# A change to a kernel

A Trainium2 kernel in raw Bass. Each change is traced through the code before it is run; then its result is given, and at the end why.

## The inputs

From the reference program:

~~~python
D_MODEL = 1024
BATCH = 1
SEQ = 256
DEPTH = 2
GRID_W = 64
SSM_WIDTH = D_MODEL
SSM_GROUP = 16
SSM_GROUPS = SSM_WIDTH // SSM_GROUP
SSM_STATE = 64
SSM_DIRS = 2
LOG_STEP_MIN = math.log(1e-3)
LOG_STEP_MAX = math.log(1e-1)
N_HEADS = 16
N_KV_HEADS = 4
HEAD_DIM = D_MODEL // N_HEADS
Q_PER_KV = N_HEADS // N_KV_HEADS
ROPE_AXIS_DIM = HEAD_DIM // 2
ROPE_THETA = 10000.0
ATTN_BLOCK = 128
QKV_WIDTH = (N_HEADS + 2 * N_KV_HEADS) * HEAD_DIM
D_FF = ((8 * D_MODEL // 3 + 127) // 128) * 128
N_EXPERTS = 8
TOP_K = 2
D_FF_EXPERT = 7 * D_MODEL // 2
N_EVEN = (DEPTH + 1) // 2
N_ODD = DEPTH // 2
NORM_EPS = 1e-6
kernel_name = "hybrid_s5_axial_gqa_moe_encoder"
~~~

The reference program's inputs, by name, type and shape:

~~~text
x: float32 [1, 256, 1024]
norm_gains: float32 [2, 4, 1024]
ssm_w_in: float32 [1, 1024, 1024]
ssm_lambda_re: float32 [1, 2, 64, 64]
ssm_lambda_im: float32 [1, 2, 64, 64]
ssm_log_step: float32 [1, 2, 64]
ssm_b_re: float32 [1, 2, 64, 64, 16]
ssm_b_im: float32 [1, 2, 64, 64, 16]
ssm_c_re: float32 [1, 2, 64, 16, 64]
ssm_c_im: float32 [1, 2, 64, 16, 64]
ssm_d: float32 [1, 1024]
ssm_w_glu: float32 [1, 1024, 1024]
ssm_w_out: float32 [1, 1024, 1024]
ffn_w_gate: float32 [1, 1024, 2816]
ffn_w_up: float32 [1, 1024, 2816]
ffn_w_down: float32 [1, 2816, 1024]
attn_w_qkv: float32 [1, 1024, 1536]
attn_q_gain: float32 [1, 64]
attn_k_gain: float32 [1, 64]
attn_w_out: float32 [1, 1024, 1024]
moe_w_router: float32 [1, 1024, 8]
moe_w_gate: float32 [1, 8, 1024, 3584]
moe_w_up: float32 [1, 8, 1024, 3584]
moe_w_down: float32 [1, 8, 3584, 1024]
~~~

## The kernel

This version passes the check below. Parts that the changes do not touch are left out, as marked.

~~~python
import concourse.bass as bass
from concourse import mybir
from contextlib import ExitStack
WIDE = (144, 256)
def hybrid_trunk(nc, x_in, norm_gains, ssm_w_in, ssm_lambda_re, ssm_lambda_im, ssm_log_step,
                 ssm_b_re, ssm_b_im, ssm_c_re, ssm_c_im, ssm_d, ssm_w_glu, ssm_w_out,
                 ffn_w_gate, ffn_w_up, ffn_w_down, attn_w_qkv, attn_q_gain, attn_k_gain,
                 attn_w_out, moe_w_router, moe_w_gate, moe_w_up, moe_w_down,
                 rope_cos, rope_sin, out, stop=99):
    f32, i32 = mybir.dt.float32, mybir.dt.int32
    ALU, ACT, AX = mybir.AluOpType, mybir.ActivationFunctionType, mybir.AxisListType
    MUL, ADD, SUB = ALU.mult, ALU.add, ALU.subtract
    P = 128
    SEQ, D = x_in.shape[1], x_in.shape[2]
    NT, KD = SEQ // P, D // P
    DIRS, GROUPS, ST = ssm_lambda_re.shape[1:]
    GC = D // GROUPS
    CH = P // GC
    NC = SEQ // CH
    GP = GROUPS // 2
    DG = DIRS * GP
    NPOW = CH + 1
    SB = 4
    NB = DG // SB
    EPS = 1e-6
    IW = 256
    ITEM = KD * IW
    SLOTS = 21
    FF_STEPS = ffn_w_gate.shape[2] // IW
    EXP, EFF = moe_w_gate.shape[1], moe_w_gate.shape[3]
    EX_STEPS = EFF // IW
    HALF = EX_STEPS // 2
    QKV = attn_w_qkv.shape[2]
    NH, HD = D // attn_q_gain.shape[1], attn_q_gain.shape[1]
    NKV = (QKV // HD - NH) // 2
    HPK = NH // NKV
    QK = NH + NKV
    assert HALF * 3 == SLOTS and EX_STEPS == 2 * HALF and CH * GC == P and NC * CH == SEQ
    ctx = ExitStack()
    with ctx:
        def sb(name, shape, dt=f32):
            return ctx.enter_context(nc.sbuf_tensor(name, shape, dt))
        sems = {}
        def sg(name):
            if name not in sems:
                sems[name] = ctx.enter_context(nc.semaphore(name))
            return sems[name]
        BIGW = 53056
        big = sb("big", [P, BIGW])
        cnt_i = sb("cnt_i", [1, EXP], i32)
        ps = ctx.enter_context(nc.psum_tensor("ps", [P, 8, 512], f32))
        x_scr = nc.dram_tensor("x_scr", (P, NT * D), f32, kind="Internal").ap()
        k_scr = nc.dram_tensor("k_scr", (GROUPS, GC, 15 * GC), f32, kind="Internal").ap()
        def at(off, *shape):
            n = 1
            for s in shape:
                n *= s
            assert off + n <= BIGW
            v = big[:, off:off + n]
            if len(shape) == 1:
                return v
            names = "abcd"[:len(shape)]
            return v.rearrange(f"p ({' '.join(names)}) -> p {' '.join(names)}",
                               **{names[i]: shape[i] for i in range(len(shape) - 1)})
        TOP = BIGW - 448
        ident = at(TOP, P)
        gcol = at(TOP + 128, 64)
        ssq = at(TOP + 192, 2)
# ... lines 69 to 74 left out
        def slot(n):
            return at((n % SLOTS) * ITEM, KD, IW)
        def slot_down(n):
            return at((n % SLOTS) * ITEM, 2, D)
        RA, RDS, RC, REZ, RB = 0, 8192, 20480, 28672, 36864
# ... lines 80 to 93 left out
        S_ = at(RDS + 4128, 2, DG, NC)
# ... lines 95 to 97 left out
        def tmp(n):
            assert n < 27
            return at(RDS + 10528 + 64 * n, DG)
# ... lines 101 to 142 left out
        UNITS = NT * NH // 2
# ... lines 144 to 174 left out
        SEL_AT = 3
        CHUNKS = EFF // P
        EI = 3 * EX_STEPS
        block = ctx.enter_context(nc.Block())
        w_in_v = [w[0].rearrange("(k p) n -> p k n", p=P) for w in (ssm_w_in, ssm_w_glu, ssm_w_out)]
        def cols(w, j):
            return w.rearrange("(k p) n -> p k n", p=P)[:, :, j * IW:(j + 1) * IW]
        def rows(w, j):
            return w[j * IW:(j + 1) * IW, :].rearrange("(f p) n -> p f n", p=P)
# ... lines 184 to 186 left out
        ITEM_QKV = len(items)
        items += [cols(attn_w_qkv[0], j) for j in range(QKV // IW)]
        ITEM_WO = len(items)
        items += [cols(attn_w_out[0], j) for j in range(D // IW)]
        ITEM_MOE = len(items)
        full = [f"item_in_slot{n}" for n in range(SLOTS)]
        def item_full(n):
            return sg(full[n % SLOTS]), 16 * (n // SLOTS + 1)
        TR_BANKS = ((0, 1, 2, 3), (4, 5, 6, 7), (0, 1, 6, 7), (0, 1, 2, 3))
        Q_BANKS, K_BANKS = (0, 1, 2, 6), (7, 3)
        def item_read(n):
            if n == ITEM_QKV - 1:
                return sg("mix_done"), 2 * NT
            if n >= ITEM_WO:
                return sg("mix_done"), 3 * NT
            if n < ITEM_QKV:
                return sg("gu_done" if n % 3 < 2 else "down_done"), 2 * (n // 3) + 2
            return sg("proj_done"), NT
        def moe_item_full(e, m):
            n = ITEM_MOE + m
            return sg(full[n % SLOTS]), 16 * (n // SLOTS + 1) + 32 * e
        @block.sync
        def _(sp):
# ... lines 210 to 234 left out
            for hf in range(2):
# ... lines 236 to 243 left out
                else:
                    sp.wait_ge(sg("y_state"), NB)
                for s in range(CH):
                    sp.dma_start(toe[hf][GC * s:GC * (s + 1), :, :],
# ... lines 248 to 276 left out
            def moe_item(e, m):
                j, kind = divmod(m, 3)
                js = slice(j * IW, (j + 1) * IW)
                if kind < 2:
                    w = (moe_w_gate, moe_w_up)[kind][0, bass.ds(e, 1), :, js].rearrange("e (k p) n -> p (e k) n", p=P)
                    dst = slot(ITEM_MOE + m)
                else:
                    w = moe_w_down[0, bass.ds(e, 1), js, :].rearrange("e (f p) n -> p (e f) n", p=P)
                    dst = slot_down(ITEM_MOE + m)
                sp.dma_start(dst, w).then_inc(sg(full[(ITEM_MOE + m) % SLOTS]), 16)
            def moe_wait_read(e, m):
                prev = m - SLOTS + (EI if m < SLOTS else 0)
                expert = e - 1 if m < SLOTS else e
                sp.wait_ge(sg("moe_gu" if prev % 3 < 2 else "moe_down"), CHUNKS * expert + 2 * (prev // 3) + 2)
# ... lines 291 to 327 left out
        def _(pool):
            step = [0]
            def link(ins):
                step[0] += 1
                ins.then_inc(sg("pool_step"), 1)
                pool.wait_ge(sg("pool_step"), step[0])
            link(pool.memset(ident[:, :], 0.0))
            pool.affine_select(out=ident[:, :], in_=ident[:, :], compare_op=ALU.not_equal, fill=1.0,
                               base=0, pattern=[[-1, P]], channel_multiplier=1).then_inc(sg("ident_ready"), 1)
            pool.memset(bbar[:, :, DG, :], 0.0).then_inc(sg("bbar_pad"), 1)
            link(pool.memset(nhalf[:, :], -0.5))
            def rstd_of(n):
                for t in range(NT):
                    pool.wait_ge(sg("ms_ready"), NT * n + t + 1)
                    pool.tensor_tensor(rstd[:, t:t + 1], msq[:, t:t + 1], nhalf[:, 0:1], ALU.pow).then_inc(sg("rstd_ready"), 1)
            def rstd_pair(n):
                for t in range(NT):
                    for i in range(2):
                        pool.wait_ge(sg("ms_ready"), NT * n + 2 * t + i + 1)
                        pool.tensor_tensor(rstd[:, t:t + 1], msq[:, t:t + 1], nhalf[:, 0:1], ALU.pow).then_inc(sg("rstd_ready"), 1)
            rstd_of(0)
            pool.wait_ge(sg("bbar_ready"), 1)
            for b in range(NB):
                d, q = divmod(b, NB // 2)
                s = slice(SB * b, SB * (b + 1))
                pt = pd[:, :, 1:NPOW, s] if d == 0 else pw[:, :, 0:CH, s]
                if b >= 2:
                    pool.wait_ge(sg("wt_ready"), b - 1)
                for i, (bi, ti) in enumerate(((0, 1), (1, 0))):
                    pool.tensor_tensor(ptmp[b % 2][i][:, 0:SB * P].rearrange("p (g s i) -> p g s i", g=SB, s=CH),
                                       bbar[:, bi, s, :].unsqueeze(2).to_broadcast([P, SB, CH, GC]),
                                       pt[:, ti].rearrange("p s g -> p g s").unsqueeze(3).to_broadcast([P, SB, CH, GC]),
                                       MUL).then_inc(sg("wt_pool"), 1)
                if b >= NB - 8:
                    if b == NB - 8:
                        pool.wait_ge(sg("uc_tr"), 4)
                    z = b - (NB - 8)
                    pool.memset(xbd.rearrange("p r g a c -> p (r g a c)")[:, z * 1024:(z + 1) * 1024], 0.0).then_inc(sg("xbd_zero"), 1)
            for b in range(NB):
                d, q = divmod(b, NB // 2)
                s = slice(SB * b, SB * (b + 1))
                pt = pw[:, :, :, s] if d == 0 else pd[:, :, :, s]
                pool.wait_ge(sg("wt_ready"), NB - 1 + b) if b < 2 else pool.wait_ge(sg("v_ready"), b - 1)
                for i, (ci, ti) in enumerate(((0, 1), (1, 0))):
                    pool.tensor_tensor(ptmp[b % 2][i].rearrange("p (g s i) -> p g s i", g=SB, s=NPOW),
                                       cP[:, ci, s, :].unsqueeze(2).to_broadcast([P, SB, NPOW, GC]),
                                       pt[:, ti].rearrange("p s g -> p g s").unsqueeze(3).to_broadcast([P, SB, NPOW, GC]),
                                       MUL).then_inc(sg("v_pool"), 1)
            rstd_pair(1)
# ... lines 377 to 406 left out
        def _(act):
            step = [0]
            def link(ins):
                step[0] += 1
                ins.then_inc(sg("act_step"), 1)
                act.wait_ge(sg("act_step"), step[0])
            def nat_sq(t, src):
                return nat[:, t, :] if len(src.shape) == 2 else nat[:, t, :].rearrange("p (a b) -> p a b", a=2)
            def sum_squares(t, src):
                act.activation(nat_sq(t, src), src, ACT.Square, accum_out=ssq[:, t:t + 1]).then_inc(sg("ssq_ready"), 1)
            def norm_sums(n, bank):
                for t in range(NT):
                    act.wait_ge(sg("mix_done"), NT * n + t + 1)
                    sum_squares(t, ps[:, bank + 2 * t:bank + 2 * t + 2, :])
                    act.wait_ge(sg("x_done"), NT * n + t + 1)
                    sum_squares(t, x[:, t, :])
            def hT_half(n, gain):
                for b in (0, 2):
                    act.wait_ge(sg("tr_ready"), 4 * n + b + 1)
                    for k in (2 * b, 2 * b + 1):
                        ins = act.activation(hT[:, k, :], ps[:, TR_BANKS[n][b], (k % 2) * SEQ:(k % 2 + 1) * SEQ], ACT.Copy,
                                             scale=1.0 if gain is None else gcol[:, gain * 8 + k:gain * 8 + k + 1])
                    ins.then_inc(sg("hT_ready"), 1)
# ... lines 430 to 449 left out
            for i in range(2):
                act.wait_ge(sg("bc_tr"), 2 * i + 2)
                bank = 5 if i == 0 else 6
                for h in range(2):
                    act.activation(bP[:, i, :, 8 * h:8 * h + 8].rearrange("p g s -> p s g"),
                                   ps[:, 5 + h, :].rearrange("p (s g) -> p s g", g=DG), ACT.Copy).then_inc(sg("bc_out"), 1)
            for i in range(2):
                act.wait_ge(sg("bc_tr"), 4 + 2 * i + 2)
                for h in range(2):
                    act.activation(cP[:, i, :, 8 * h:8 * h + 8].rearrange("p g s -> p s g"),
                                   ps[:, 5 + h, :].rearrange("p (s g) -> p s g", g=DG), ACT.Copy).then_inc(sg("bc_out"), 1)
            act.wait_ge(sg("u_tok_in"), 16 * NT * CH)
            act.wait_ge(sg("bc_tr"), 8)
            act.activation(u_grp[0:NC].rearrange("p g s i -> p s g i"),
                           u_tok[0:NC].rearrange("p s (g i) -> p s g i", i=GC), ACT.Copy).then_inc(sg("u_grp_ready"), 1)
            for b in range(4):
                act.wait_ge(sg("uc_tr"), b + 1)
                act.activation(uc[:, 16 * b:16 * b + 16, :].rearrange("p g c -> p (g c)"), ps[:, b, :], ACT.Copy).then_inc(sg("uc_ready"), 1)
            for b in range(NB):
                if b >= 2:
                    act.wait_ge(sg("s_mm"), b - 1)
# ... lines 471 to 474 left out
                if b >= 1:
                    act.wait_ge(sg("s_mm"), b)
                    act.activation(S_[:, :, SB * (b - 1):SB * b, :].rearrange("p r g c -> p r (g c)"),
                                   ps[:, 4 + (b - 1) % 2, 0:256].rearrange("p (r x) -> p r x", r=2), ACT.Copy).then_inc(sg("s_out"), 1)
            act.wait_ge(sg("s_mm"), NB)
            act.activation(S_[:, :, SB * (NB - 1):SB * NB, :].rearrange("p r g c -> p r (g c)"),
                           ps[:, 4 + (NB - 1) % 2, 0:256].rearrange("p (r x) -> p r x", r=2), ACT.Copy).then_inc(sg("s_out"), 1)
            def states_placed(d):
                g = slice(GP * d, GP * (d + 1))
                for r in range(2):
                    act.wait_ge(sg("x_nat"), 2 * d + r + 1)
                    for a in range(2):
                        h = slice(64 * a, 64 * a + 64)
                        act.activation(xbd[h, r, g, a, 1:NC], zz[h, r, g, 0:NC - 1], ACT.Copy).then_inc(sg("x_ready"), 1)
            act.wait_ge(sg("xbd_zero"), 8)
            states_placed(0)
            for b in range(NB):
                d, q = divmod(b, NB // 2)
                act.wait_ge(sg("k_mm"), b + 1)
                lo = CH - 1 if d == 0 else 0
# ... lines 495 to 500 left out
                if d == 1:
                    ins = act.activation(kzero[:, :, q, :],
                                         ps[:, 4 + 2 * (b % 2):6 + 2 * (b % 2), (CH - 1) * GC:CH * GC], ACT.Copy)
                ins.then_inc(sg("k_out"), 1)
                if b == NB // 2 - 1:
                    states_placed(1)
            for b in range(5):
# ... lines 508 to 565 left out
            def gathered(e, other, count):
                for b in (0, 2):
                    act.wait_ge(sg("gather_mm"), 4 * e + b + 1)
                    ins = act.activation(xg[:, 2 * b:2 * b + 2, :], ps[:, b, :].rearrange("p (k n) -> p k n", k=2), ACT.Copy)
                    if b == 2:
                        ins.then_inc(sg("xg_ready"), 2)
                    else:
                        ins.then_inc(sg(other), count)
            def selection_transposed(e):
                act.wait_ge(sg("selg_tr"), e + 1)
                act.activation(sel_gT.rearrange("p a b n -> p (a b n)"), ps[:, 6, :], ACT.Copy).then_inc(sg("selgT_ready"), 1)
# ... lines 577 to 621 left out
        def _(dve):
            step = [0]
            def link(ins):
                step[0] += 1
                ins.then_inc(sg("dve_step"), 1)
                dve.wait_ge(sg("dve_step"), step[0])
            def tt(o, a, b, op):
                link(dve.tensor_tensor(o, a, b, op))
            def mean_square(n, t):
                dve.wait_ge(sg("ssq_ready"), n + 1)
                dve.tensor_scalar(msq[:, t:t + 1], ssq[:, t:t + 1], 1.0 / D, EPS, MUL, ADD).then_inc(sg("ms_ready"), 1)
                dve.wait_ge(sg("rstd_ready"), n + 1)
            def pre_norm(n, t, gain_row=None):
                mean_square(n, t)
                if gain_row is None:
                    dve.tensor_scalar(nat[:, t, :], x[:, t, :], rstd[:, t:t + 1], None, MUL).then_inc(sg("nat_ready"), 1)
                else:
                    dve.scalar_tensor_tensor(nat[:, t, :], x[:, t, :], rstd[:, t:t + 1], gain_row, MUL, MUL).then_inc(sg("nat_ready"), 1)
            def norms(n, bank, gain_row=None):
                for t in range(NT):
                    mean_square(NT + 2 * NT * n + 2 * t, t)
                    dve.wait_ge(sg("post_gain_in"), 16 * (n + 1))
                    link(dve.scalar_tensor_tensor(nat[:, t, :], ps[:, bank + 2 * t:bank + 2 * t + 2, :].rearrange("p a b -> p (a b)"),
                                                  rstd[:, t:t + 1], post_gain[:, :], MUL, MUL))
                    dve.tensor_tensor(x[:, t, :], x[:, t, :], nat[:, t, :], ADD).then_inc(sg("x_done"), 1)
                    dve.wait_ge(sg("x_done"), NT * n + t + 1)
                    pre_norm(NT + 2 * NT * n + 2 * t + 1, t, gain_row)
            def hT_half(n, gain):
                for b in (1, 3):
                    dve.wait_ge(sg("tr_ready"), 4 * n + b + 1)
                    for k in (2 * b, 2 * b + 1):
                        ins = dve.tensor_scalar(hT[:, k, :], ps[:, TR_BANKS[n][b], (k % 2) * SEQ:(k % 2 + 1) * SEQ],
                                                1.0 if gain is None else gcol[:, gain * 8 + k:gain * 8 + k + 1], None, MUL)
                    ins.then_inc(sg("hT_ready"), 1)
            dve.wait_ge(sg("lam_in"), 48)
            dve.tensor_copy(raw_l[0:DG, 2, :].rearrange("g (a p) -> g a p", a=2),
                            raw_s[0:DG, :].unsqueeze(2).to_broadcast([DG, 2, ST])).then_inc(sg("lstep_spread"), 1)
            for t in range(NT):
                pre_norm(t, t)
            dve.wait_ge(sg("gain_in"), 32)
            dve.tensor_copy(raw_dx[0:GROUPS, :, :], raw_d[0:GROUPS, :].unsqueeze(1).to_broadcast([GROUPS, CH, GC])).then_inc(sg("d_spread"), 1)
            lr, li, st, ea, mag, rs, rc_, sn, cs = (tmp(i) for i in range(9))
            dve.wait_ge(sg("lam_tr"), 1)
# ... lines 665 to 670 left out
            MAGIC = 12582912.0
# ... lines 672 to 675 left out
            PI = 3.1415925
# ... lines 677 to 687 left out
            def cmul(o_re, o_im, a, b, shape, t1, t2):
                tt(t1, a[0], b[0], MUL)
                tt(t2, a[1], b[1], MUL)
                link(dve.tensor_tensor(o_re, t1, t2, SUB))
                tt(t1, a[0], b[1], MUL)
                tt(t2, a[1], b[0], MUL)
                link(dve.tensor_tensor(o_im, t1, t2, ADD))
# ... lines 695 to 736 left out
            while n < NC:
                bb = [v.unsqueeze(2).to_broadcast([P, DG, n]) for v in cur]
                t1 = at(REZ + 4096, DG, n)
                t2 = at(REZ + 4096 + 1024, DG, n)
# ... lines 741 to 745 left out
                n *= 2
            dve.wait_ge(sg("bc_out"), 4)
            m1 = at(REZ + 4096, DG, GC)
            m2 = at(REZ + 4096 + 1024, DG, GC)
            qb = [v.unsqueeze(2).to_broadcast([P, DG, GC]) for v in (qr, qi)]
            tt(m1, bP[:, 0], qb[0], MUL)
            tt(m2, bP[:, 1], qb[1], MUL)
# ... lines 753 to 759 left out
            def build_wt(b):
                d = b // (NB // 2)
                s = slice(SB * b, SB * (b + 1))
                pt = pd[:, :, 1:NPOW, s] if d == 0 else pw[:, :, 0:CH, s]
                v4 = [m[:, 0:SB * P].rearrange("p (g s i) -> p g s i", g=SB, s=CH) for m in mtmp]
                for i in range(2):
                    ins = dve.tensor_tensor(v4[i], bbar[:, i, s, :].unsqueeze(2).to_broadcast([P, SB, CH, GC]),
                                            pt[:, i].rearrange("p s g -> p g s").unsqueeze(3).to_broadcast([P, SB, CH, GC]), MUL)
                link(ins)
                if b >= 2:
# ... lines 770 to 772 left out
                dve.tensor_tensor(wt[b % 2][:, 1].rearrange("p g x -> p (g x)"), ptmp[b % 2][0][:, 0:SB * P], ptmp[b % 2][1][:, 0:SB * P], ADD).then_inc(sg("wt_ready"), 1)
            for b in range(NB):
                build_wt(b)
            m2_, m4_, m8_ = tmp(21), tmp(22), tmp(25)
# ... lines 777 to 779 left out
            def chunk_scan(d, step):
# ... lines 781 to 783 left out
                if step == 0:
                    dve.wait_ge(sg("s_out"), NB // 2 * (d + 1))
                    dve.tensor_tensor(z0, s0, c0, MUL)
                    tt(t8, s1, c1, MUL)
# ... lines 788 to 792 left out
                elif step == 2:
                    link(dve.tensor_copy(r8t[:, :, :], m8_[:, g].unsqueeze(2).to_broadcast([P, GP, NC])))
                    link(dve.memset(r8t[:, :, 0:1], 0.0))
                elif step < 5:
# ... lines 797 to 811 left out
            def k_zero(hf):
                dve.wait_ge(sg("k_out"), NB // 2 + 4 * (hf + 1))
                v = kall[:, :, 4 * hf:4 * hf + 4, CH - 1, :]
                dve.tensor_tensor(v, v, kzero[:, :, 4 * hf:4 * hf + 4, :], ADD).then_inc(sg("k_final"), 1)
            for b in range(NB):
                d = b // (NB // 2)
                s = slice(SB * b, SB * (b + 1))
                pt = pw[:, :, :, s] if d == 0 else pd[:, :, :, s]
                v4 = [m.rearrange("p (g s i) -> p g s i", g=SB, s=NPOW) for m in mtmp]
                for i in range(2):
                    ins = dve.tensor_tensor(v4[i], cP[:, i, s, :].unsqueeze(2).to_broadcast([P, SB, NPOW, GC]),
                                            pt[:, i].rearrange("p s g -> p g s").unsqueeze(3).to_broadcast([P, SB, NPOW, GC]), MUL)
                link(ins)
                if b >= 2:
# ... lines 826 to 834 left out
            k_zero(1)
            dve.wait_ge(sg("y_state"), NB)
            tt(ud[:, :, :], uc[:, :, :], dcol[:, :].unsqueeze(2).to_broadcast([P, GROUPS, NC]), MUL)
            for b in range(5):
                if b < 4:
# ... lines 840 to 868 left out
            for w in range(2):
                for i, (cs_, par) in enumerate(((0, 0), (1, 1), (1, 0), (0, 1))):
                    ins = dve.tensor_tensor(rope_t[:, w, i], rope_raw[:, cs_],
                                            qk_gain[:, w, par::2].unsqueeze(1).to_broadcast([P, NT, HD // 2]), MUL)
            link(ins)
            def finish_heads(q):
                t, h0 = divmod(q, 2)
                dve.wait_ge(sg("probs_ready"), 8 * (q + 1))
                dve.wait_ge(sg("pv_done"), 4 * (q + 1))
                link(dve.reciprocal(prcp[:, 8 * q:8 * q + 8], psum_[:, 8 * q:8 * q + 8]))
                dve.tensor_tensor(o_nat[:, t, h0 * 512:(h0 + 1) * 512].rearrange("p (h d) -> p h d", d=HD),
                                  ps[:, 6 + q % 2, :].rearrange("p (h d) -> p h d", d=HD),
                                  prcp[:, 8 * q:8 * q + 8].unsqueeze(2).to_broadcast([P, 8, HD]), MUL).then_inc(sg("o_ready"), 1)
            dve.wait_ge(sg("x_stored"), 16)
            for t in range(NT):
# ... lines 884 to 891 left out
                tt(v, ps[:, 3 * t:3 * t + 3, :].rearrange("p b n -> p (b n)")[:, 0:QK * HD].rearrange("p (h d) -> p h d", d=HD),
                   hrs[:, hs_].unsqueeze(2).to_broadcast([P, QK, HD]), MUL)
                for h0, nh in ((0, 8), (8, 8), (NH, NKV)):
                    hs = slice(h0, h0 + nh)
                    for i in range(4):
                        ins = dve.tensor_tensor(rope_m[i][:, 0:nh], v[:, hs, (i % 2)::2],
                                                rope_t[:, h0 // NH, i, t].unsqueeze(1).to_broadcast([P, nh, HD // 2]), MUL)
                    link(ins)
                    if h0 < NH:
# ... lines 901 to 913 left out
            def score_max(u):
                dve.wait_ge(sg("scores_ready"), u + 1)
                link(dve.tensor_reduce(nmax[:, 2 * u:2 * u + 2], ps[:, 2 * (u % 2):2 * (u % 2) + 2, 0:SEQ], AX.X, ALU.max))
                dve.tensor_scalar(nmax[:, 2 * u:2 * u + 2], nmax[:, 2 * u:2 * u + 2], -HD ** -0.5, None, MUL).then_inc(sg("smax_ready"), 1)
# ... lines 918 to 929 left out
                dve.wait_ge(sg("oT_tr"), b + 1)
                dve.tensor_copy(hT[:, 2 * b:2 * b + 2, :], ps[:, b, :].rearrange("p (k n) -> p k n", k=2)).then_inc(sg("hT_ready"), 1)
            dve.wait_ge(sg("x_back"), 16)
            dve.wait_ge(sg("moe_gain_in"), 16)
            norms(2, 4, moe_gain)
            if stop <= 3:
                return
            hT_half(3, None)
            dve.wait_ge(sg("route_consts"), 1)
            dve.wait_ge(sg("logits_mm"), 1)
            link(dve.tensor_copy(logit[:, :, :], ps[:, 4, 0:NT * EXP].rearrange("p (t e) -> p t e", t=NT)))
            link(dve.tensor_reduce(lmax, logit, AX.X, ALU.max))
            dve.tensor_tensor(lshift, logit, lmax.unsqueeze(2).to_broadcast([P, NT, EXP]), SUB).then_inc(sg("logits_shifted"), 1)
            lj = logit.unsqueeze(2).to_broadcast([P, NT, EXP, EXP])
            li_ = logit.unsqueeze(3).to_broadcast([P, NT, EXP, EXP])
            dve.tensor_tensor(gt_, lj, li_, ALU.is_gt)
            tt(eq_, lj, li_, ALU.is_equal)
            tt(eq_, eq_, lower_e.unsqueeze(1).to_broadcast([P, NT, EXP, EXP]), MUL)
            tt(gt_, gt_, eq_, ADD)
            link(dve.tensor_reduce(beats, gt_, AX.X, ADD))
            dve.tensor_scalar(chosen[:, :, 0:EXP], beats, 1.5, None, ALU.is_lt).then_inc(sg("chosen_ready"), 1)
            dve.wait_ge(sg("chosen_ready"), 1)
            dve.wait_ge(sg("logits_exp"), 1)
            tt(wexp, wexp, chosen[:, :, 0:EXP], MUL)
            link(dve.tensor_reduce(wsum, wexp, AX.X, ADD))
            link(dve.reciprocal(wsum, wsum))
            tt(gate[:, :, 0:EXP], wexp, wsum.unsqueeze(2).to_broadcast([P, NT, EXP]), MUL)
            dve.wait_ge(sg("rank_mm"), 1)
            link(dve.tensor_copy(rank[:, :, 0:EXP], ps[:, 5, 0:NT * EXP].rearrange("p (t e) -> p t e", t=NT)))
            dve.tensor_copy(cnt_i[0:1, :], ps[0:1, 6, 0:EXP]).then_inc(sg("counts_ready"), 1)
            def selection(dst, weight, e, sem):
                for t in range(NT):
                    dve.tensor_scalar(dst[:, t, :], iota[:, :], rank[:, t, bass.ds(e, 1)], weight[:, t, bass.ds(e, 1)],
                                      ALU.is_equal, MUL).then_inc(sg(sem), 1)
            selection(sel, chosen, 0, "sel_ready")
            dve.wait_ge(sg("counts_ready"), 1)
            def gathered(e):
                for b in (1, 3):
                    dve.wait_ge(sg("gather_mm"), 4 * e + b + 1)
                    dve.tensor_copy(xg[:, 2 * b:2 * b + 2, :], ps[:, b, :].rearrange("p (k n) -> p k n", k=2)).then_inc(sg("xg_ready"), 1)
            def add_scattered(e):
                for q in range(4):
                    dve.wait_ge(sg("scatter_mm"), 4 * e + q + 1)
                    if q == 0:
                        dve.wait_ge(sg("acc_done"), 4 * e + 1)
                    av = acc[:, :, q * SEQ:(q + 1) * SEQ]
                    dve.tensor_tensor(av, av, ps[:, 4 + q, :].rearrange("p (t n) -> p t n", t=NT), ADD).then_inc(sg("acc_done"), 1)
            def expert_narrow(e, T):
                M = P // T
                gathered(e)
                for s in range(EX_STEPS):
                    dve.wait_ge(sg("moe_sil"), CHUNKS * e + 2 * s + 2)
                    if s >= 2:
                        dve.wait_ge(sg("moe_down"), CHUNKS * e + 2 * (s - 1))
                    dve.tensor_tensor(m_hid[s % 2], m_sil[s % 2], ps[:, s % 2, SEQ:2 * SEQ], MUL).then_inc(sg("moe_hid"), 2)
                    if s == 0:
                        dve.wait_ge(sg("acc_done"), 4 * e + 1)
                        for t in range(NT):
                            dve.tensor_scalar(sel_g[:, t, 0:P].rearrange("p (r m) -> p r m", r=T),
                                              iota[:, 0:M].unsqueeze(1).to_broadcast([P, T, M]),
                                              rank[:, t, bass.ds(e, 1)], gate[:, t, bass.ds(e, 1)], ALU.is_equal, MUL).then_inc(sg("selg_ready"), 1)
                        selection(sel, chosen, e + 1, "sel_ready")
                dve.wait_ge(sg("moe_down"), CHUNKS * (e + 1))
                dve.tensor_copy(y_lo[:, 512:1024], ps[:, 3, :]).then_inc(sg("y_ready"), 2)
                add_scattered(e)
            def expert_wide(e):
                gathered(e)
                for c in range(CHUNKS):
                    dve.wait_ge(sg("moe_sil"), CHUNKS * e + c + 1)
                    if c >= 2:
                        dve.wait_ge(sg("moe_down"), CHUNKS * e + c - 1)
                    dve.tensor_tensor(m_hid[c % 2], m_sil[c % 2], ps[:, c % 2, SEQ:2 * SEQ], MUL).then_inc(sg("moe_hid"), 1)
                    if c == SEL_AT:
                        dve.wait_ge(sg("acc_done"), 4 * e + 1)
                        selection(sel_g, gate, e, "selg_ready")
                        selection(sel, chosen, e + 1, "sel_ready")
                dve.wait_ge(sg("moe_down"), CHUNKS * (e + 1))
                for b in (1, 3):
                    dve.tensor_copy(yT[:, 2 * b:2 * b + 2, :], ps[:, 2 + b, :].rearrange("p (k n) -> p k n", k=2)).then_inc(sg("yT_ready"), 1)
                dve.wait_ge(sg("y_tr"), 2 * e + 1)
                dve.tensor_copy(y_lo[:, 512:1024], ps[:, 7, :]).then_inc(sg("y_ready"), 1)
                dve.wait_ge(sg("y_tr"), 2 * e + 2)
                dve.tensor_copy(y_hi[:, 512:1024], ps[:, 1, :]).then_inc(sg("y_ready"), 1)
                add_scattered(e)
            with dve.Fori(0, EXP) as e:
                n = dve.value_load(cnt_i[0:1, bass.ds(e, 1)], min_val=0, max_val=SEQ)
                with dve.If(n > P // 2):
                    with dve.If(n > P):
                        expert_wide(e)
                    with dve.Else():
                        expert_narrow(e, 1)
                with dve.Else():
                    with dve.If(n > P // 4):
                        expert_narrow(e, 2)
                    with dve.Else():
                        expert_narrow(e, 4)
            dve.wait_ge(sg("last_gain_in"), 16)
            dve.wait_ge(sg("x_back"), 32)
            dve.wait_ge(sg("acc_done"), 4 * EXP + 1)
            for t in range(NT):
                mean_square(NT + 2 * NT * 3 + t, t)
                link(dve.scalar_tensor_tensor(acc[:, t, :], acc[:, t, :], rstd[:, t:t + 1], last_gain[:, :], MUL, MUL))
                dve.tensor_tensor(acc[:, t, :], acc[:, t, :], nat[:, t, :], ADD).then_inc(sg("y_final"), 1)
        @block.tensor
        def _(pe):
            def keep_warm(n):
                for _ in range(n):
                    pe.matmul(ps[:, 7, :], ident[:, :], ident[:, :].unsqueeze(1).to_broadcast([P, 4, P]), start=True, stop=True)
            def transposed_nat(n):
                for t in range(NT):
                    pe.wait_ge(sg("nat_ready"), NT * n + t + 1)
                    for k in range(KD):
                        m = pe.transpose(ps[:, TR_BANKS[n][k // 2], (k % 2) * SEQ + t * P:(k % 2) * SEQ + (t + 1) * P],
                                         nat[:, t, k * P:(k + 1) * P], ident[:, :])
                        if t == NT - 1 and k % 2 == 1:
                            m.then_inc(sg("tr_ready"), 1)
            id64 = ident[0:64, 0:64]
            pe.wait_ge(sg("ident_ready"), 1)
            pe.wait_ge(sg("lam_in"), 48)
            pe.wait_ge(sg("lstep_spread"), 1)
            for i in range(3):
                m = pe.transpose(ps[:, 4, 64 * i:64 * i + 64], raw_l[0:DG, i, :], id64)
            m.then_inc(sg("lam_tr"), 1)
            pe.wait_ge(sg("gain_in"), 32)
            pe.transpose(ps[:, 7, 0:64], raw_g[0:64, :], id64).then_inc(sg("gain_tr"), 1)
            pe.wait_ge(sg("d_spread"), 1)
            pe.wait_ge(sg("gcol_ready"), 1)
            pe.transpose(ps[:, 7, 64:128], raw_dx[0:GROUPS, :, :].rearrange("g t o -> g (t o)"), id64).then_inc(sg("d_tr"), 1)
            transposed_nat(0)
            pe.wait_ge(sg("hT_ready"), 4)
            for t in range(NT):
                for i in range(4):
                    if t == 0:
                        pe.wait_ge(sg(f"mix_w{i}"), 16)
                    for k in range(KD):
                        m = pe.matmul(ps[:, 2 * t + i // 2, (i % 2) * IW:(i % 2 + 1) * IW], hT[:, k, t * P:(t + 1) * P],
                                      w_in[:, i, k, :], start=k == 0, stop=k == KD - 1)
                m.then_inc(sg("u_mm"), 1)
            pe.wait_ge(sg("b_in"), 32)
            pe.wait_ge(sg("c_in"), 64)
            for r in range(4):
                if r >= 1:
                    pe.wait_ge(sg("bc_out"), 2 * r)
                for h in range(2):
                    for s in range(8):
                        src = raw_b[0:DG, r, :, 8 * h + s] if r < 2 else raw_c[0:DG, r - 2, 8 * h + s, :]
                        m = pe.transpose(ps[:, 5 + h, 64 * s:64 * s + 64], src, id64)
                    m.then_inc(sg("bc_tr"), 1)
            pe.wait_ge(sg("u_grp_ready"), 1)
            pe.wait_ge(sg("u_act"), 2)
            for b in range(4):
                for g in range(16 * b, 16 * b + 16):
                    m = pe.transpose(ps[:, b, (g % 16) * NC:(g % 16 + 1) * NC],
                                     u_grp[0:NC, g, :, :].rearrange("c s i -> c (s i)"), ident[0:NC, 0:NC])
                m.then_inc(sg("uc_tr"), 1)
            def w_transposes(b):
                pe.wait_ge(sg("wt_ready"), b + 1)
                if b >= 2:
                    pe.wait_ge(sg("w_out_act"), 2 * (b - 1))
                if b == 0:
                    pe.wait_ge(sg("uc_ready"), 4)
                for g in range(SB):
                    for r in range(2):
                        n = 2 * g + r
                        m = pe.transpose(ps[:, 2 * (b % 2) + n // 4, (n % 4) * P:(n % 4 + 1) * P], wt[b % 2][:, r, g, :], ident[:, :])
                    if g % 2 == 1:
                        m.then_inc(sg("w_tr"), 1)
            def s_matmuls(b):
                pe.wait_ge(sg("w_out_act"), 2 * (b + 1))
                if b >= 2:
                    pe.wait_ge(sg("s_out"), b - 1)
                d = b // (NB // 2)
                for g in range(SB):
                    gp = (SB * b + g) % GP
                    for a in range(2):
                        rhs = uc[:, 2 * gp + a, :] if d == 0 else uc[:, 2 * gp + a, ::-1]
                        for r in range(2):
                            m = pe.matmul(ps[64 * a:64 * a + 64, 4 + b % 2, r * P + g * NC:r * P + (g + 1) * NC],
                                          wm[b % 2][:, g, r, 64 * a:64 * a + 64], rhs, start=True, stop=True)
                m.then_inc(sg("s_mm"), 1)
            for b in range(NB):
                w_transposes(b)
                if b >= 1:
                    s_matmuls(b - 1)
            s_matmuls(NB - 1)
            pe.wait_ge(sg("s_out"), NB)
            for b in range(NB):
                d = b // (NB // 2)
                pe.wait_ge(sg("v_ready"), b + 1)
                v = vv[b % 2]
                if b >= 2:
                    pe.wait_ge(sg("k_out"), b - 1)
                k0 = 0 if d == 0 else 1
                for r in range(2):
                    for g in range(SB):
                        dg = SB * b + g
                        for a in range(2):
                            m = pe.matmul(ps[32 * g:32 * g + 32, 4 + 2 * (b % 2) + a, 0:P],
                                          bbar[64 * a:64 * a + 64, r, dg:dg + 2, :].rearrange("p g i -> p (g i)"),
                                          v[64 * a:64 * a + 64, r, g, k0:k0 + CH, :].rearrange("p t o -> p (t o)"),
                                          start=r == 0, stop=r == 1)
                m.then_inc(sg("k_mm"), 1)
                y0 = 1 if d == 0 else 0
                pe.wait_ge(sg("x_ready"), 4 * (d + 1))
                for g in range(SB):
                    dg = SB * b + g
                    gp = dg % GP
                    for r in range(2):
                        rhs = xbd[:, r, dg, :, :] if d == 0 else xbd[:, r, dg, :, ::-1]
                        m = pe.matmul(ps[:, gp // 8, (gp % 8) * 64:(gp % 8 + 1) * 64],
                                      v[:, r, g, y0:y0 + CH, :].rearrange("p t o -> p (t o)"), rhs,
                                      start=(d == 0 and gp % 8 == 0 and r == 0), stop=False, skip_group_check=True)
                m.then_inc(sg("y_state"), 1)
            for b in range(5):
                if b < 4:
                    if b % 2 == 0:
                        pe.wait_ge(sg(f"toe_in{b // 2}"), 16 * CH)
                    for g in range(16 * b, 16 * b + 16):
                        m = pe.matmul(ps[:, b, (g % 16) * NC:(g % 16 + 1) * NC], toe[g // 32][:, g % 32, :], uc[:, g, :],
                                      start=False, stop=True, skip_group_check=True)
                    m.then_inc(sg("y_mm"), 1)
                if b >= 1:
                    pe.wait_ge(sg("gelu"), b)
                    for r in range(4 * (b - 1), 4 * b):
                        if r >= 4:
                            pe.wait_ge(sg("g_tok_act" if r % 2 == 0 else "g_tok_dve"), (r - 4) // 2 + 1)
                        for g in range(4 * r, 4 * r + 4):
                            m = pe.transpose(ps[0:NC, 4 + r % 4, (g % 4) * P:(g % 4 + 1) * P], yg[:, g, :], ident[:, :])
                        m.then_inc(sg("g_tr"), 1)
            pe.wait_ge(sg("g_tok_act"), 8)
            pe.wait_ge(sg("g_tok_dve"), 8)
            for b in range(4):
                for k in (2 * b, 2 * b + 1):
                    for t in range(CH):
                        m = pe.transpose(ps[:, b, (k % 2) * SEQ + t * NC:(k % 2) * SEQ + (t + 1) * NC],
                                         g_tok[0:NC, t, k * P:(k + 1) * P], ident[0:NC, 0:NC])
                m.then_inc(sg("gT_tr"), 1)
            pe.wait_ge(sg("gT_ready"), 4)
            for m_ in range(KD):
                if m_ % 2 == 0:
                    pe.wait_ge(*((sg(f"mix_w{m_ // 2}"), 32) if m_ < 6 else (sg("glu_w3"), 16)))
                if m_ >= 4:
                    pe.wait_ge(sg("m_ready"), m_ - 3)
                for k in range(KD):
                    m = pe.matmul(ps[:, 4 + m_ % 4, 0:SEQ], w_glu[:, m_ // 2, k, (m_ % 2) * P:(m_ % 2 + 1) * P],
                                  gT[:, k, :], start=k == 0, stop=k == KD - 1)
                m.then_inc(sg("glu_mm"), 1)
            pe.wait_ge(sg("m_ready"), 8)
            for t in range(NT):
                for i in range(4):
                    if t == 0:
                        pe.wait_ge(sg(f"mix_w{i}"), 48 if i < 3 else 32)
                    for k in range(KD):
                        m = pe.matmul(ps[:, 2 * t + i // 2, (i % 2) * IW:(i % 2 + 1) * IW], mT[:, k, t * P:(t + 1) * P],
                                      w_out0[:, i, k, :], start=k == 0, stop=k == KD - 1)
                m.then_inc(sg("mix_done"), 1)
            if stop <= 1:
                return
            transposed_nat(1)
            pe.wait_ge(sg("hT_ready"), 8)
            def ffn_down(c):
                n = 3 * (c // 2) + 2
                pe.wait_ge(*item_full(n))
                pe.wait_ge(sg("hid_ready"), c + 1)
                for t in range(NT):
                    for h in range(2):
                        m = pe.matmul(ps[:, 2 + 2 * t + h, :], hid[c % 2][:, t * P:(t + 1) * P],
                                      slot_down(n)[:, c % 2, h * 512:(h + 1) * 512], start=c == 0, stop=c == 2 * FF_STEPS - 1)
                    if c == 2 * FF_STEPS - 1:
                        m.then_inc(sg("mix_done"), 1)
                if c < 2 * FF_STEPS - 1:
                    m.then_inc(sg("down_done"), 1)
            for c in range(2 * FF_STEPS):
                if c >= 2:
                    pe.wait_ge(sg("hid_ready"), c - 1)
                for i in range(2):
                    n = 3 * (c // 2) + i
                    pe.wait_ge(*item_full(n))
                    for k in range(KD):
                        m = pe.matmul(ps[:, c % 2, i * SEQ:(i + 1) * SEQ], slot(n)[:, k, (c % 2) * P:(c % 2 + 1) * P],
                                      hT[:, k, :], start=k == 0, stop=k == KD - 1)
                m.then_inc(sg("gu_done"), 1)
                if c >= 1:
                    ffn_down(c - 1)
            ffn_down(2 * FF_STEPS - 1)
            if stop <= 2:
                return
            transposed_nat(2)
            pe.wait_ge(sg("hT_ready"), 12)
            for t in range(NT):
                for i in range(QKV // IW):
                    pe.wait_ge(*item_full(ITEM_QKV + i))
                    for k in range(KD):
                        m = pe.matmul(ps[:, 3 * t + i // 2, (i % 2) * IW:(i % 2 + 1) * IW], hT[:, k, t * P:(t + 1) * P],
                                      slot(ITEM_QKV + i)[:, k, :], start=k == 0, stop=k == KD - 1)
                m.then_inc(sg("proj_done"), 1)
            for t in range(NT):
                if t == NT - 1:
                    keep_warm(15)
                pe.wait_ge(sg("rope_done"), t + 1)
                for k in range(KD):
                    m = pe.transpose(ps[:, Q_BANKS[k // 2], (k % 2) * SEQ + t * P:(k % 2) * SEQ + (t + 1) * P],
                                     qkv[:, t, k * P:(k + 1) * P], ident[:, :])
                    if t == NT - 1 and k % 2 == 1:
                        m.then_inc(sg("q_tr"), 1)
            for b in range(2):
                for k in (2 * b, 2 * b + 1):
                    for t in range(NT):
                        m = pe.transpose(ps[:, K_BANKS[b], (k % 2) * SEQ + t * P:(k % 2) * SEQ + (t + 1) * P],
                                         k_dup[:, t, k].rearrange("p c d -> p (c d)"), ident[:, :])
                m.then_inc(sg("k_tr"), 1)
            pe.wait_ge(sg("qT_ready"), 6)
            def scores(u):
                t, hp = divmod(u, NH // 2)
                if u >= 2:
                    pe.wait_ge(sg("probs_ready"), 2 * (u - 1))
                for h in range(2):
                    m = pe.matmul(ps[:, 2 * (u % 2) + h, 0:SEQ], qT[64 * h:64 * h + 64, hp, t * P:(t + 1) * P],
                                  kT[64 * h:64 * h + 64, 2 * hp // HPK, :], start=True, stop=True)
                m.then_inc(sg("scores_ready"), 1)
            def prob_transposes(u):
                pe.wait_ge(sg("probs_ready"), 2 * (u + 1))
                if u >= 2:
                    pe.wait_ge(sg("probT_ready"), u - 1)
                for h in range(2):
                    for c in range(NT):
                        m = pe.transpose(ps[:, 4 + u % 2, (2 * h + c) * P:(2 * h + c + 1) * P], prob[u % 2][:, h, c * P:(c + 1) * P], ident[:, :])
                m.then_inc(sg("p_tr"), 1)
            def prob_values(u):
                t, hp = divmod(u, NH // 2)
                pe.wait_ge(sg("probT_ready"), u + 1)
                if u % 4 == 0 and u >= 8:
                    pe.wait_ge(sg("o_ready"), u // 4 - 1)
                kv = 2 * hp // HPK
                for h in range(2):
                    for c in range(NT):
                        m = pe.matmul(ps[:, 6 + (u // 4) % 2, (2 * (u % 4) + h) * HD:(2 * (u % 4) + h + 1) * HD], probT[u % 2][:, h, c, :],
                                      qkv[:, c, (QK + kv) * HD:(QK + kv + 1) * HD], start=c == 0, stop=c == NT - 1)
                m.then_inc(sg("pv_done"), 1)
# ... lines 1269 to 1276 left out
            for b in range(4):
                for k in (2 * b, 2 * b + 1):
                    for t in range(NT):
                        m = pe.transpose(ps[:, b, (k % 2) * SEQ + t * P:(k % 2) * SEQ + (t + 1) * P],
                                         o_nat[:, t, k * P:(k + 1) * P], ident[:, :])
                m.then_inc(sg("oT_tr"), 1)
            pe.wait_ge(sg("hT_ready"), 16)
# ... lines 1284 to 1300 left out
            pe.wait_ge(sg("chosen_ready"), 1)
            pe.matmul(ps[:, 5, 0:EXP], upper[:, :], chosen[:, 0, 0:EXP], start=True, stop=True)
            pe.matmul(ps[:, 5, EXP:2 * EXP], ones[:, :], chosen[:, 0, 0:EXP], start=True, stop=False)
            pe.matmul(ps[:, 5, EXP:2 * EXP], upper[:, :], chosen[:, 1, 0:EXP], start=False, stop=True)
            for t in range(NT):
                m = pe.matmul(ps[0:1, 6, 0:EXP], ones[:, 0:1], chosen[:, t, 0:EXP], start=t == 0, stop=t == NT - 1)
            m.then_inc(sg("rank_mm"), 1)
            pe.wait_ge(sg("counts_ready"), 1)
            def gather(e, V):
                pe.wait_ge(sg("sel_ready"), NT * (e + 1))
                for b in range(4):
                    for k in (2 * b, 2 * b + 1):
                        for t in range(NT):
                            m = pe.matmul(ps[:, b, (k % 2) * SEQ:(k % 2) * SEQ + V], h_moe[:, t, k * P:(k + 1) * P],
                                          sel[:, t, 0:V], start=t == 0, stop=t == NT - 1)
                    m.then_inc(sg("gather_mm"), 1)
                pe.wait_ge(sg("xg_ready"), 4 * (e + 1))
            def expert_narrow(e, T):
# ... lines 1319 to 1321 left out
                def transposes(s):
# ... lines 1323 to 1325 left out
                    if T == 1:
                        for f in range(2):
                            m = pe.transpose(ps[:, 4 + s % 2, f * P:(f + 1) * P], m_hid[s % 2][:, f * P:(f + 1) * P], ident[:, :])
                    elif T == 2:
                        m = pe.transpose(ps[:, 4 + s % 2, 0:P], m_hid[s % 2][:, 0:P], ident[:, :])
                    else:
                        for a in range(2):
                            m = pe.matmul(ps[64 * a:64 * a + 64, 4 + s % 2, 0:64], m_hid[s % 2][:, 0:64], ident[:, 64 * a:64 * a + 64],
                                          start=True, stop=True)
                    m.then_inc(sg("hid_tr"), 1)
                def down(s):
                    pe.wait_ge(*moe_item_full(e, 3 * s + 2))
                    pe.wait_ge(sg("hidT_ready"), EX_STEPS * e + s + 1)
                    dn = slot_down(ITEM_MOE + 3 * s + 2)
                    n = min(D // T, 512)
                    for f in range(2):
                        for j in range(max(T, 2)):
                            o = ps[M * j:M * j + M, 2, 0:n] if T > 1 else ps[:, 2 + j, :]
                            m = pe.matmul(o, m_hidT[s % 2][:, f * M:(f + 1) * M], dn[:, f, j * n:(j + 1) * n],
                                          start=s == 0 and f == 0, stop=s == EX_STEPS - 1 and f == 1)
                    m.then_inc(sg("moe_down"), 2)
                for s in range(EX_STEPS):
# ... lines 1348 to 1361 left out
                    if s == SEL_AT:
                        pe.wait_ge(sg("selg_ready"), NT * (e + 1))
                        for t in range(NT):
                            m = pe.transpose(ps[:, 6, t * P:(t + 1) * P], sel_g[:, t, 0:P], ident[:, :])
                            if t == 0:
                                m.then_inc(sg("y_tr"), 2)
# ... lines 1368 to 1373 left out
                for q in range(4):
                    j = q * T // 4
                    y0 = (q - j * 4 // T) * SEQ
                    for t in range(NT):
                        m = pe.matmul(ps[:, 4 + q, t * SEQ:(t + 1) * SEQ], sel_gT[M * j:M * j + M, 0, t, :],
                                      y_lo[M * j:M * j + M, y0:y0 + SEQ], start=True, stop=True)
                    m.then_inc(sg("scatter_mm"), 1)
            def expert_wide(e, V):
                gather(e, V)
                def down(c):
                    n = ITEM_MOE + 3 * (c // 2) + 2
                    pe.wait_ge(*moe_item_full(e, n - ITEM_MOE))
                    pe.wait_ge(sg("moe_hid"), CHUNKS * e + c + 1)
                    if c == 0:
                        pe.wait_ge(sg("acc_done"), 4 * e + 1)
                    for k in range(KD):
                        m = pe.matmul(ps[:, 2 + k // 2, (k % 2) * SEQ:(k % 2) * SEQ + V], slot_down(n)[:, c % 2, k * P:(k + 1) * P],
                                      m_hid[c % 2][:, 0:V], start=(c == 0 and k % 2 == 0), stop=c == CHUNKS - 1, skip_group_check=True)
                    m.then_inc(sg("moe_down"), 1)
                for c in range(CHUNKS):
# ... lines 1394 to 1404 left out
                    if c == SEL_AT + 3:
                        pe.wait_ge(sg("selg_ready"), NT * (e + 1))
                        for ct in range(NT):
                            for t in range(NT):
                                m = pe.transpose(ps[:, 6, (NT * ct + t) * P:(NT * ct + t + 1) * P], sel_g[:, t, ct * P:(ct + 1) * P], ident[:, :])
                                if ct == 0 and t == 0:
                                    m.then_inc(sg("hid_tr"), EX_STEPS)
# ... lines 1412 to 1414 left out
                for ct in range(2):
                    for k in range(KD):
                        m = pe.transpose(ps[:, (6 if ct == 0 else 0) + k // 4, (k % 4) * P:(k % 4 + 1) * P],
                                         yT[:, k, ct * P:(ct + 1) * P], ident[:, :])
                    m.then_inc(sg("y_tr"), 1)
                pe.wait_ge(sg("selgT_ready"), e + 1)
# ... lines 1421 to 1444 left out
_INS = ("x", "norm_gains", "ssm_w_in", "ssm_lambda_re", "ssm_lambda_im", "ssm_log_step", "ssm_b_re", "ssm_b_im",
# ... lines 1446 to 1448 left out
def rope_tables(seq, axis_dim, grid_w=64, theta=10000.0):
    import numpy as np
    freqs = np.float32(theta) ** (-np.arange(0, axis_dim, 2, dtype=np.float32) / np.float32(axis_dim))
    token = np.arange(seq)
    ang = np.concatenate([(token // grid_w).astype(np.float32)[:, None] * freqs,
                          (token % grid_w).astype(np.float32)[:, None] * freqs], axis=1).astype(np.float32)
    return np.cos(ang).astype(np.float32), np.sin(ang).astype(np.float32)
def build(nc, inputs, stop=99):
    import numpy as np
    arrays = {f"in_{n}": np.ascontiguousarray(inputs[n]) for n in _INS}
    seq, head = arrays["in_x"].shape[1], arrays["in_attn_q_gain"].shape[1]
    arrays["rope_cos"], arrays["rope_sin"] = rope_tables(seq, head // 2)
    args = [nc.dram_tensor(n, a.shape, mybir.dt.from_np(a.dtype), kind="ExternalInput").ap() for n, a in arrays.items()]
    out = nc.dram_tensor("out", arrays["in_x"].shape, mybir.dt.float32, kind="ExternalOutput").ap()
    hybrid_trunk(nc, *args, out, stop)
    return arrays, out
def kernel(**inputs):
    import concourse.bacc as bacc
    from concourse.bass_utils import run_bass_kernel_spmd
    nc = bacc.Bacc("TRN2", target_bir_lowering=False, num_devices=1)
    arrays, _ = build(nc, inputs)
    return run_bass_kernel_spmd(nc, [arrays], core_ids=[0]).results[0]["out"]
~~~

## The check

Each version is built for the chip and then run in the instruction-level simulator with its race detector on. The run must end, and the outputs must be finite and agree with the reference within bounds. A version can fail by a data race, a semaphore race, a deadlock, NaN or inf, wrong values, a read of memory that it has not written, or a refusal by the build. The simulator fills memory that was never written with NaN and refuses most reads of bytes that still belong to an earlier tile. The race detector takes semaphore waits and drains, with what follows from them, as order. Queue order serves between TensorE's matmuls and transposes, except in the row-tile case below; on another engine it does not order a compute instruction's write after an earlier compute instruction's read, whatever the distance. It also counts as data races, when nothing orders them, two engines on one PSUM bank and 32-partition quadrant, reads included; two matmuls from different row tiles of one tiling mode into one bank and quadrant; and two Pool instructions in which different Q7 cores both read or both write the same 16 partitions, the cores being counted from each operand's start partition. A wait on an engine's compute instruction covers its earlier compute instructions. Most reads of SBUF or PSUM bytes last written under another tensor's name are refused, padding included.

## Change 1, to the kernel above

~~~diff
--- before.py
+++ after.py
@@ -1032,9 +1032,9 @@
                 dve.tensor_tensor(acc[:, t, :], acc[:, t, :], nat[:, t, :], ADD).then_inc(sg("y_final"), 1)
         @block.tensor
         def _(pe):
-            def keep_warm(n):
+            def keep_warm(n, bank=7):
                 for _ in range(n):
-                    pe.matmul(ps[:, 7, :], ident[:, :], ident[:, :].unsqueeze(1).to_broadcast([P, 4, P]), start=True, stop=True)
+                    pe.matmul(ps[:, bank, :], ident[:, :], ident[:, :].unsqueeze(1).to_broadcast([P, 4, P]), start=True, stop=True)
             def transposed_nat(n):
                 for t in range(NT):
                     pe.wait_ge(sg("nat_ready"), NT * n + t + 1)
@@ -1107,11 +1107,14 @@
                             m = pe.matmul(ps[64 * a:64 * a + 64, 4 + b % 2, r * P + g * NC:r * P + (g + 1) * NC],
                                           wm[b % 2][:, g, r, 64 * a:64 * a + 64], rhs, start=True, stop=True)
                 m.then_inc(sg("s_mm"), 1)
+            pe.wait_ge(sg("bc_out"), 8)
+            keep_warm(6, 6)
             for b in range(NB):
                 w_transposes(b)
                 if b >= 1:
                     s_matmuls(b - 1)
             s_matmuls(NB - 1)
+            keep_warm(12, 6)
             pe.wait_ge(sg("s_out"), NB)
             for b in range(NB):
                 d = b // (NB // 2)
@@ -1143,6 +1146,9 @@
             for b in range(5):
                 if b < 4:
                     if b % 2 == 0:
+                        if b == 0:
+                            pe.wait_ge(sg("k_out"), NB)
+                            keep_warm(5)
                         pe.wait_ge(sg(f"toe_in{b // 2}"), 16 * CH)
                     for g in range(16 * b, 16 * b + 16):
                         m = pe.matmul(ps[:, b, (g % 16) * NC:(g % 16 + 1) * NC], toe[g // 32][:, g % 32, :], uc[:, g, :],
~~~

### Trace

1. Hunks, in order.
 - `keep_warm(n, bank=7)` gains a bank argument; the existing `keep_warm(15)` keeps bank 7.
 - Before the W/S loop: PE waits `bc_out` 8, then six 512-column matmuls into bank 6.
 - After `s_matmuls(NB - 1)`: twelve matmuls into bank 6, with no new wait.
 - In the Toeplitz loop at b = 0: PE waits `k_out` NB, then five matmuls into bank 7.
 No SBUF buffer and no semaphore is added.

2. Sizes. CH = 128/16 = 8, NC = 256/8 = 32, GP = 32, DG = 64, NB = 16. Operands are `ident` [128,128] as stationary and a broadcast [128,4,128] as moving, fp32, so the output is 512 columns: one full 2 KiB bank. SBUF sources and a PSUM destination are legal for TensorE. `ident` is written by Pool before `ident_ready`, which PE awaits at its first lines. The inputs are finite.

3. Can `bc_out` reach 8 before PE proceeds? ACT increments it in two loops of 2 x 2: four for bP, four for cP. The last pair waits `bc_tr` 4 + 2 + 2 = 8. PE raises `bc_tr` twice for each r = 0..3, reaching 8 before the new wait. PE also already waited `u_grp_ready`, which ACT issues after those eight copies. No cycle; the new wait holds already at that point.

4. Who else holds bank 6 during the first six matmuls? The transposes for h = 1 write `ps[:, 6, ...]`, and ACT reads it through `ps[:, 5 + h, :]`; the last read carries the eighth `bc_out`, and a wait on it covers earlier ACT instructions. DVE takes bP from SBUF after its wait on `bc_out` 4, and cP from SBUF behind a later wait. The other early users print as bank 4 (`lam_tr`), bank 7 (gain and D transposes) and banks 0 to 3 (`u_mm`, `uc_tr`). Bank 6 is free.

5. Does the W/S loop meet bank 6? `w_transposes(b)` writes `2 * (b % 2) + n // 4`: b = 0 gives 0,1; b = 7 gives 2,3; b = 15 gives 2,3. `s_matmuls` writes `4 + b % 2`: 4 or 5. ACT reads S from `4 + (b - 1) % 2` and finally from bank 5. So while the twelve matmuls run in bank 6, ACT can be reading bank 5 for b = 15, which is a different bank. The part of the W copies left out serves the transposes' banks; nothing printed sends them to 6.

6. What follows the twelve? For b = 0, `k_mm` writes banks 4,5, after `s_out` 16. For b = 1, a = 0 writes bank 6 with 64-row operands, a = 1 writes bank 7. Is the write after the warm write ordered? Both are TensorE. The warm matmul uses all 128 rows; the K matmul uses rows 0:64. The conflict named for TensorE is between different row tiles of one tiling mode; these are two modes, and the full array is not a second row tile of the 64-row mode. The Trainium skill's TensorE page says matmuls start and complete in program order. The full-row `y_state` matmuls of b = 0 also stand between. This is the least comfortable pair, yet no printed rule breaks.

7. Values after it: each K group begins with `start=r == 0`. By the skill's PSUM page, a starting matmul clears the written bits for its bank and quadrants and overwrites its own columns. Every g = 0..3 starts in its own quadrant 32g, and columns 0:128 are overwritten, so identity values do not leak into K. Columns beyond 128 are not produced by K matmuls; the printed zero-term reader takes `(CH - 1) * GC:CH * GC` = 112:128.

8. Third place. `k_mm` for b = 15 writes `4 + 2 * 1 + a` = 6,7. ACT copies them and raises `k_out` once per b; the wait `b - 1` in the PE loop and `k_zero(1)` waiting 8 + 8 = 16 agree with one per trip. `k_out` 16 therefore covers ACT's K reads of bank 7, including b = 13 and earlier ones.

9. Could that wait hang? ACT needs `k_mm` 16, issued by PE already, and `states_placed(1)` at b = 7 needs `x_nat`. PE itself waited `x_ready` 8 for d = 1, so that was met. DVE's scans rest on `s_out`, not on the Toeplitz matmuls. The following `toe_in` waits come afterwards and feed nothing backward. No deadlock.

10. Open accumulations: `y_state` leaves banks 0 to 3 with `stop=False` and the Toeplitz matmuls add with `start=False`. The warm matmuls clear bits only in bank 7 (earlier, bank 6), so those sums survive. Bank 7's next writer is r = 3 of `ps[0:NC, 4 + r % 4, ...]`, a full-row transpose on the same queue. Its reader waits `g_tr`, after the warm writes. The old D and gain data in bank 7 were already overwritten by `k_mm` at b = 1.

11. Semaphores: both new waits look at counts raised by ACT alone and never cleared in the printed text; no increment moves.

12. Forecast: it should pass. The riskiest access is the bank 6 warm write followed by K matmuls of b = 1, closed by TensorE queue order and by `start=r == 0`; the bank 7 write is closed by `pe.wait_ge(sg("k_out"), NB)`.

Verdict before the run: it passes the check (chance of passing: 89 in 100).

### Result

The version passed the check.

## Why change 1 passed

A near version failed with a data race:

~~~text
PsumBankConflict: PSUM bank conflict (core 0): PE WRITE(ps) and the earlier DVE READ(ps) both use PSUM bank 7, partitions 0-31, and nothing orders them: the earlier instruction is DVE instruction #96 and engine PE is only synchronized with DVE instructions through #46.
Prior Instruction I-1718 : DVE TensorCopy wait:S[d_tr]>=1 out=[dt.float32@big_set+52352:[[53056, 128], [1, 64]]] in=[dt.float32@ps_set+3648:[[4096, 128], [1, 64]]]  update:S[dve_step]++1
[cut]
~~~

From that version to this one:

~~~diff
--- before.py
+++ after.py
@@ -1033,7 +1033,7 @@
         @block.tensor
         def _(pe):
-            def keep_warm(n):
+            def keep_warm(n, bank=7):
                 for _ in range(n):
-                    pe.matmul(ps[:, 7, :], ident[:, :], ident[:, :].unsqueeze(1).to_broadcast([P, 4, P]), start=True, stop=True)
+                    pe.matmul(ps[:, bank, :], ident[:, :], ident[:, :].unsqueeze(1).to_broadcast([P, 4, P]), start=True, stop=True)
             def transposed_nat(n):
                 for t in range(NT):
@@ -1108,5 +1108,6 @@
                                           wm[b % 2][:, g, r, 64 * a:64 * a + 64], rhs, start=True, stop=True)
                 m.then_inc(sg("s_mm"), 1)
-            keep_warm(6)
+            pe.wait_ge(sg("bc_out"), 8)
+            keep_warm(6, 6)
             for b in range(NB):
                 w_transposes(b)
@@ -1114,5 +1115,5 @@
                     s_matmuls(b - 1)
             s_matmuls(NB - 1)
-            keep_warm(12)
+            keep_warm(12, 6)
             pe.wait_ge(sg("s_out"), NB)
             for b in range(NB):
~~~

The easiest place to break is the first warm burst, `keep_warm(6, 6)`. The gain and D transposes use bank 7, and a DVE TensorCopy waiting `d_tr` reads `ps` from element 3648 = 7 * 512 + 64, the columns of `ps[:, 7, 64:128]`. In the near version `keep_warm(6)` wrote bank 7 before any PE wait covered that read. The message says so: DVE instruction #96, with PE synchronized only through #46.

Here the burst goes to bank 6. Its last readers are ACT's copies of `ps[:, 5 + h, :]`, covered by `pe.wait_ge(sg("bc_out"), 8)`. PE's earlier wait on `u_grp_ready`, raised by a later ACT instruction, covers them too, so the bank number is what removes the reported fault.

The deciding rule, from the check and the message, is that two engines in one PSUM bank and quadrant need order, reads included; the Trainium skill's PSUM page supports it for the chip. Bank 7 is next written by the K matmuls of b = 1, after PE's waits on `wt_ready` and `v_ready`, which likely postdate #96 on DVE. The last burst, `keep_warm(5)`, follows those and `k_out` NB.

The trace in hindsight. The forecast was right. Step 4 decided it: bank 6 is free once `bc_out` is 8. Step 10 disposes of the D data in bank 7 as "already overwritten by `k_mm` at b = 1", which is true of columns 0:128 but never asks what orders DVE's read before that overwrite; DVE's `wt_ready` and `v_ready` likely do. Step 12 ranked a PE-to-PE pair highest, while the near run shows the real hazard was a DVE reader of bank 7. Steps 4 (the cP wait), 5 (the W copies), 9 (the scans) and 10 (the `g_tr` reader) lean on left-out lines. The simulator pass settles the row-tile doubt of step 6 and the hang of step 9 for the checker only.

To carry over. When dummy matmuls are added into a PSUM bank, list each other engine that last read or wrote that bank, even small early setup copies, and find a PE wait that covers that access, directly or through another engine. A semaphore showing that the data was written does not cover its reader.
